# A change to a kernel

A Trainium2 kernel in Tile. Each change is traced through the code before it is run; then its result is given, and at the end why.

## The inputs

From the reference program:

~~~python
D_MODEL = 2048
BATCH = 1
SEQ = 512
DEPTH = 1
CHUNK = 64
HEAD_DIM = 128
N_HEADS_SB = 8
N_HEADS_FOX = 8
W_SB = N_HEADS_SB * HEAD_DIM
W_FOX = N_HEADS_FOX * HEAD_DIM
MIX_WIDTH = W_SB + W_FOX
IN_COLS = 3 * W_SB + 3 * W_FOX + N_HEADS_FOX
D_FF = 4 * D_MODEL
Q_BLOCK = 128
EPS = 1e-6
kernel_name = "hybrid_stickbreaking_fox_block"
_drawn_inputs = setup_inputs
def setup_inputs(seed: int = 0) -> dict:
    key = jax.random.key(seed)
    ks = jax.random.split(key, 12)
    f32 = jnp.float32
    x = jax.random.normal(ks[0], (BATCH, SEQ, D_MODEL), f32)
    g_attn = 1.0 + 0.05 * jax.random.normal(ks[1], (DEPTH, D_MODEL), f32)
    w_in = jax.random.normal(ks[2], (DEPTH, D_MODEL, IN_COLS), f32) * D_MODEL ** -0.5
    b_f = jax.random.uniform(ks[3], (DEPTH, N_HEADS_FOX), f32, 1.0, 4.0)
    g_out_sb = 1.0 + 0.05 * jax.random.normal(ks[4], (DEPTH, W_SB), f32)
    g_out_fox = 1.0 + 0.05 * jax.random.normal(ks[5], (DEPTH, W_FOX), f32)
    w_out = jax.random.normal(ks[6], (DEPTH, MIX_WIDTH, D_MODEL), f32) * MIX_WIDTH ** -0.5
    g_mlp = 1.0 + 0.05 * jax.random.normal(ks[7], (DEPTH, D_MODEL), f32)
    w_up = jax.random.normal(ks[8], (DEPTH, D_MODEL, D_FF), f32) * D_MODEL ** -0.5
    w_down = jax.random.normal(ks[9], (DEPTH, D_FF, D_MODEL), f32) * D_FF ** -0.5
    g_final = 1.0 + 0.05 * jax.random.normal(ks[10], (D_MODEL,), f32)
    return {"x": x, "g_attn": g_attn, "w_in": w_in, "b_f": b_f,
            "g_out_sb": g_out_sb, "g_out_fox": g_out_fox, "w_out": w_out,
            "g_mlp": g_mlp, "w_up": w_up, "w_down": w_down, "g_final": g_final}
def setup_inputs(seed=0):
    import zlib
    import numpy as np
    out = dict(_drawn_inputs(seed))
    spreads = {}
    factors = {}
    for name, (base, spread) in spreads.items():
        noise = np.random.default_rng([zlib.crc32(name.encode()), seed]).standard_normal(out[name].shape)
        drawn = base * np.exp(spread * noise) if base else spread * noise
        out[name] = __import__('jax').numpy.asarray(drawn.astype(out[name].dtype))
    for name, factor in factors.items():
        out[name] = (out[name] * factor).astype(out[name].dtype)
    return out
~~~

## The kernel

This version passes the check below.

~~~python
from contextlib import ExitStack
import concourse.bass as bass
import concourse.tile as tile
from concourse import mybir
from concourse._compat import with_exitstack
from concourse.masks import make_identity
F32 = mybir.dt.float32
F32R = mybir.dt.float32r
AF = mybir.ActivationFunctionType
ALU = mybir.AluOpType
PSUM = bass.MemoryType.PSUM
P = 128
NT = 512
TB = NT // P
D = 2048
KC = D // P
NH = 8
DFF = 4 * D
EPS = 1e-6
SCALE = P ** -0.5
NEG = -1.0e30
WSB = NH * P
O1 = 6 * WSB
NU = DFF // P // 2
OFF_Q = [896, 1024, 512, 0]
OFF_T = [0, 512, 1024, 896]
@with_exitstack
def block_kernel(ctx, tc, x, g_attn, w_in, b_f, g_out_sb, g_out_fox, w_out, g_mlp, w_up, w_down, g_final, y):
    nc = tc.nc
    pe, act, dve, pool, sp = nc.tensor, nc.scalar, nc.vector, nc.gpsimd, nc.sync
    x = x[0]
    y = y[0]
    w_in, w_out, w_up, w_down = w_in[0], w_out[0], w_up[0], w_down[0]
    cp = ctx.enter_context(tc.tile_pool(name="const", bufs=1))
    wp = ctx.enter_context(tc.tile_pool(name="w", bufs=3))
    cp.tile([P, 96], F32, name="pad0")
    pad = ctx.enter_context(tc.tile_pool(name="pad", bufs=1, side="right"))
    pad.tile([P, 120], F32, name="pad2")
    up_cm = tc.tile_pool(name="u", bufs=1, side="right")
    up = up_cm.__enter__()
    dp = ctx.enter_context(tc.tile_pool(name="dp", bufs=1, space=bass.MemoryType.DRAM))
    acc_cm = tc.tile_pool(name="acc", bufs=4, space=PSUM)
    acc = acc_cm.__enter__()
    lows = [None]
    def split(hi, lo, src, scale=None):
        if scale is None:
            ins = act.copy(hi, src)
            lows[0] = dve.tensor_tensor(lo, src, hi.bitcast(F32), op=ALU.subtract)
        else:
            ins = act.mul(hi, src, scale)
            dve.scalar_tensor_tensor(lo, src, scale, hi.bitcast(F32), op0=ALU.mult, op1=ALU.subtract)
        return ins
    more_parts, turn = [], [0]
    def hi_lo(n):
        turn[0] += 1
        i = turn[0] % (3 + len(more_parts))
        if i >= 3:
            return [w[:, :n] for w in more_parts[i - 3]()]
        return [wp.tile([P, 2 * NT], F32R, tag=f"w{c}", name=f"w{c}")[:, :n] for c in "hl"]
    def load_w(src, a, b):
        raw = wp.tile([P, a, b], F32, tag="wraw", name="wraw")
        src = src if isinstance(src, list) else [src]
        for i, r in enumerate(src):
            n = b // len(src)
            sp.dma_start(raw[:, :, i * n:(i + 1) * n], r)
        out = []
        per = min(a, 2 * NT // b)
        for i in range(0, a, per):
            hi, lo = (w.rearrange("p (a b) -> p a b", a=per) for w in hi_lo(per * b))
            split(hi, lo, raw[:, i:i + per, :])
            out += [(hi[:, j, :], lo[:, j, :]) for j in range(per)]
        return out
    def mm3(out, sh, sl, mh, ml, first, last):
        pe.matmul(out, sh, mh, start=first, stop=False, skip_group_check=True)
        pe.matmul(out, sh, ml, start=False, stop=False, skip_group_check=True)
        pe.matmul(out, sl, mh, start=False, stop=last, skip_group_check=True)
    def rsqrt(out, v, a, b):
        act.activation(a, v, AF.Ln)
        act.activation(a, a, AF.Exp, scale=-0.5)
        dve.scalar_tensor_tensor(b, a, -0.5, v, op0=ALU.mult, op1=ALU.mult)
        dve.tensor_tensor(b, b, a, op=ALU.mult)
        dve.scalar_tensor_tensor(out, b, 1.5, a, op0=ALU.add, op1=ALU.mult)
    def row_rstd(ss, name):
        v = cp.tile([P, TB], F32, name=name + "v")
        dve.tensor_reduce(v, ss, axis=mybir.AxisListType.X, op=ALU.add)
        dve.tensor_scalar(v, v, 1.0 / D, EPS, op0=ALU.mult, op1=ALU.add)
        a = cp.tile([P, TB], F32, name=name + "a")
        b = cp.tile([P, TB], F32, name=name + "b")
        rsqrt(v, v, a, b)
        return v
    def along_free(trp, r, wide):
        for t in range(TB):
            dve.tensor_copy(wide[:, t * P:(t + 1) * P], r[:, t:t + 1].to_broadcast([P, P]))
        ps = trp.tile([P, NT], F32, tag="tr", name="trb")
        for t in range(TB):
            pe.transpose(ps[:, t * P:(t + 1) * P], wide[:, t * P:(t + 1) * P], ident)
        return ps
    def u_tile(c):
        return tuple(up.tile([P, NT], F32R, tag=f"u{p}{c}", name=f"u{p}") for p in "hl")
    ident = cp.tile([P, P], F32, name="ident")
    make_identity(nc, ident)
    g_rows = cp.tile([KC, P], F32, name="g_rows")
    act.dma_start(g_rows, g_attn[0].rearrange("(h p) -> h p", p=P))
    act.preload_act_table_set("natural_log_exp_and_others")
    g_in = cp.tile([P, KC], F32, name="g_in")
    g_rest = cp.tile([P, KC + 2 * NH], F32, name="g_rest")
    g_up, g_sb, g_fx = g_rest[:, :KC], g_rest[:, KC:KC + NH], g_rest[:, KC + NH:]
    bf = cp.tile([P, NH], F32, name="bf")
    cp.tile([P, 16], F32, name="pad1")
    ss1 = cp.tile([P, TB, 4], F32, name="ss1")[:, :, :2]
    ss2 = cp.tile([P, TB, 4], F32, name="ss2")
    ss3 = cp.tile([P, TB, 4], F32, name="ss3")
    mixp_cm = tc.tile_pool(name="mix", bufs=1, side="right")
    mixp = mixp_cm.__enter__()
    mixed = mixp.tile([P, 2 * NH, NT], F32, name="mixed")
    with (
        tc.tile_pool(name="hp", bufs=1) as hp,
        tc.tile_pool(name="att", bufs=1, side="right") as at,
    ):
        utri = at.tile([P, P], F32R, name="utri")
        onesr = at.tile([P, P], F32R, name="onesr")
        hH = hp.tile([P, KC, NT], F32R, name="hH")
        hL = hp.tile([P, KC, NT], F32R, name="hL")
        xq = x.rearrange("(t p) c -> p t c", p=P)
        def transpose_x(k, trp):
            c, i = divmod(k, 4)
            ps = trp.tile([P, NT], F32, tag="tr", name="tr")
            for t in range(TB):
                pe.transpose(ps[:, t * P:(t + 1) * P], mixed[:, 4 * c + t, i * P:(i + 1) * P], ident)
            return split(hH[:, k, :], hL[:, k, :], ps, g_in[:, k:k + 1])
        def accumulate_v(c0, m, steps, prepare=None, more=None):
            per = NT // m
            banks = [acc.tile([P, NT], F32, tag="acc", name="accv") for _ in range(2 if more is not None else TB // per)]
            if more is not None:
                banks += [more.tile([P, NT], F32, tag="more", name="accm") for _ in range(2)]
            ps = [banks[t // per][:, t % per * m:(t % per + 1) * m] for t in range(TB)]
            k1 = 0
            for step in steps:
                k0, k1 = k1, k1 + step
                if prepare is not None:
                    prepare(k0, step)
                w = load_w([w_in[k0 * P:(k0 + step) * P, c:c + m // len(c0)].rearrange("(a p) c -> p a c", p=P) for c in c0],
                           step, m)
                for t in range(TB):
                    ts = slice(t * P, (t + 1) * P)
                    for i in range(step):
                        k = k0 + i
                        mm3(ps[t], hH[:, k, ts], hL[:, k, ts], *w[i], k == 0 and t % per == 0, k == KC - 1)
            return ps
        def take_v(ps, pairs=1):
            vs = [tuple(at.tile([P, TB, 2 * P], F32R, tag=f"v{c}", name=f"v{c}", bufs=3) for c in "hl") for _ in range(pairs)]
            for t in range(TB):
                for i, (vh, vl) in enumerate(vs):
                    split(vh[:, t, :], vl[:, t, :], ps[t][:, i * 2 * P:(i + 1) * 2 * P], r1[:, t:t + 1])
            return vs
        def project_q(c0, c, rb):
            ps = acc.tile([P, NT], F32, tag="acc", name="accq")
            step = 8
            for k0 in range(0, KC, step):
                w = load_w(w_in[k0 * P:(k0 + step) * P, c0:c0 + P].rearrange("(a p) c -> p a c", p=P), step, P)
                for i in range(step):
                    k = k0 + i
                    mm3(ps, *w[i], hH[:, k, :], hL[:, k, :], k == 0, k == KC - 1)
            f = at.tile([P, NT], F32, tag="uh4", name="qf")
            dve.tensor_tensor(f, ps, rb, op=ALU.mult)
            hi, lo = u_tile(c)
            split(hi, lo, f)
            return hi, lo
        def wide(name, dt=F32):
            return at.tile([P, 1280], dt, tag=name, name=name)
        def scores(q, k):
            s = atp.tile([P, 1536], F32, tag="s", name="s")
            for i in (3, 2, 0, 1):
                n = (i + 1) * P
                qs = slice(i * P, (i + 1) * P)
                mm3(s[:, OFF_Q[i]:OFF_Q[i] + n], q[0][:, qs], q[1][:, qs], k[0][:, :n], k[1][:, :n], i != 0, True)
            return s[:, :1280]
        def rows(w):
            return [w[:, OFF_Q[i]:OFF_Q[i] + (i + 1) * P] for i in range(TB)]
        def causal(w, op, fill):
            for d, n in ((w[:, P:1280].rearrange("p (a b) -> p a b", b=384)[:, :, 256:], 3), (w[:, 896:1024], 1)):
                pool.affine_select(out=d, in_=d, compare_op=op, fill=fill, base=0,
                                   pattern=[[0, n], [-1, P]] if n > 1 else [[-1, P]], channel_multiplier=1)
        def weigh(h, v, hc, w, gv, left=2):
            pt = atp.tile([P, 1536], F32, tag="s", name="pt")
            with ExitStack() as after:
                for i in range(TB)[::-1]:
                    for j in range(i + 1):
                        ins = pe.transpose(pt[:, OFF_T[j] + (i - j) * P:OFF_T[j] + (i - j + 1) * P],
                                           w[:, OFF_Q[i] + j * P:OFF_Q[i] + (j + 1) * P], ident)
                        if (i, j) == (TB - 1, 0):
                            after.enter_context(tc.issue_after(ins.ins))
            ph, pl = wide("ph", F32R), wide("pl", F32R)
            split(ph, pl, pt[:, :1280])
            hs = slice(hc * P, (hc + 1) * P)
            if left == 0:
                oq = atp.tile([P, 1536], F32, tag="s", name="oq")
                o, q = oq[:, :NT], oq[:, NT:2 * NT]
            else:
                o, q = atp.tile([P, NT], F32, tag="o", name="o"), None
            for j in range(TB):
                n = NT - j * P
                js = slice(OFF_T[j], OFF_T[j] + n)
                mm3(o[:, j * P:], v[0][:, j, hs], v[1][:, j, hs], ph[:, js], pl[:, js], j == 0, j == TB - 1)
            if left == 0:
                os_, ra = (at.tile([P, NT], F32, name=f"{c}_last") for c in ("os", "ra"))
            else:
                os_ = at.tile([P, NT], F32, tag="ul4", name="os")
                ra = at.tile([P, NT], F32, tag="uh5", name="ra")
            if left == 1:
                n1 = at.tile([P, 2 * NT], F32, tag="vh", name="n1", bufs=3)
                n2 = at.tile([P, 2 * NT], F32R, tag="vl", name="n2", bufs=3)
            else:
                n1, n2 = wide("ph"), wide("pl", F32R)
            sq, va = n1[:, :NT], n1[:, NT:2 * NT]
            sh, sl = n2[:, :NT], n2[:, NT:2 * NT]
            act.copy(os_, o)
            dve.tensor_tensor(sq, os_, os_, op=ALU.mult)
            split(sh, sl, sq)
            if q is None:
                q = atp.tile([P, NT], F32, tag="o", name="ssq")
            pe.matmul(q, onesr, sh, start=True, stop=False)
            pe.matmul(q, onesr, sl, start=False, stop=True)
            dve.tensor_scalar(va, q, 1.0 / P, EPS, op0=ALU.mult, op1=ALU.add)
            rsqrt(va, va, ra, sq)
            dve.scalar_tensor_tensor(mixed[:, h, :], os_, gv, va, op0=ALU.mult, op1=ALU.mult)
        def attend_sb(h, v, hc, q, k):
            s = scores(q, k)
            w = wide("w")
            act.activation(w, s, AF.Abs)
            act.activation(w, w, AF.Exp, scale=-1.0)
            act.activation(w, w, AF.Ln, bias=1.0)
            dve.scalar_tensor_tensor(w, s, 0.0, w, op0=ALU.max, op1=ALU.add)
            causal(w, ALU.is_gt, 0.0)
            for r in rows(w):
                dve.tensor_tensor_scan(r[:, ::-1], r[:, ::-1], r[:, ::-1], 0.0, op0=ALU.add, op1=ALU.max)
            dve.tensor_tensor(w, s, w, op=ALU.subtract)
            act.activation(w, w, AF.Exp)
            causal(w, ALU.is_gt, 0.0)
            weigh(h, v, hc, w, g_sb[:, h:h + 1], NH - 1 - h)
        def attend_fox(h, v, hc, q, k):
            ck = atp.tile([P, NT], F32, tag="o", name="ck")
            pe.matmul(ck, nsel[:, h, :], ckT, start=True, stop=True)
            cb = at.tile([P, NT], F32, tag="ul5", name="cb")
            act.copy(cb, ck)
            s = scores(q, k)
            w = wide("w")
            for i, r in enumerate(rows(s)):
                dve.scalar_tensor_tensor(rows(w)[i], r, cq[:, i, h:h + 1], cb[:, :(i + 1) * P], op0=ALU.add, op1=ALU.add)
            causal(w, ALU.is_ge, NEG)
            ml = at.tile([P, P], F32, tag="ml", name="ml")
            mx, l = ml[:, :TB], ml[:, 16:16 + TB]
            for i, r in enumerate(rows(w)):
                dve.tensor_reduce(mx[:, i:i + 1], r, axis=mybir.AxisListType.X, op=ALU.max)
            dve.tensor_scalar(mx, mx, -1.0, None, op0=ALU.mult)
            for i, r in enumerate(rows(w)):
                act.activation(r, r, AF.Exp, bias=mx[:, i:i + 1], accum_out=l[:, i:i + 1])
            dve.reciprocal(l, l)
            for i, r in enumerate(rows(w)):
                dve.tensor_scalar(r, r, l[:, i:i + 1], None, op0=ALU.mult)
            weigh(NH + h, v, hc, w, g_fx[:, h:h + 1])
        o0 = 3 * WSB
        order = [NH + h for h in (6, 7, 0, 1, 2, 3, 4, 5)] + list(range(NH))
        def v_columns(h):
            return 2 * WSB + h * P if h < NH else o0 + 2 * WSB + (h - NH) * P
        with tc.tile_pool(name="tr0", bufs=2, space=PSUM) as trp:
            def columns(out, v, n):
                ps = trp.tile([P, NT], F32, tag="tr", name="trg")
                pe.transpose(ps[:, :n], v, ident[:n, :n])
                dve.tensor_copy(out, ps[:, :n])
            def column_vectors(out, *rows):
                n = sum(r.shape[0] for r in rows)
                v = at.tile([n, P], F32, tag="rows", name="rows")
                i = 0
                for r in rows:
                    act.dma_start(v[i:i + r.shape[0], :], r)
                    i += r.shape[0]
                columns(out, v, n)
            X_AT = {0: 1, 1: 1, 2: 2, 4: 2, 6: 2, 8: 4, 12: 4}
            xb = mixed.rearrange("p (c t) n -> p c t n", t=TB)
            def prepare(k, step):
                if k in X_AT:
                    c, i = divmod(k, 4)
                    sp.dma_start(mixed[:, 4 * c:4 * c + 4, i * P:(i + X_AT[k]) * P], xq[:, :, k * P:(k + X_AT[k]) * P])
                if k == 0:
                    columns(g_in, g_rows, KC)
                for j in range(k, k + step):
                    last = transpose_x(j, trp)
                    if j >= KC // 2:
                        for t in range(TB):
                            for c in (0, 2):
                                if j == (KC // 2 + t if c == 0 else KC - 1):
                                    with tc.issue_after(last.ins):
                                        junk = wide("ph")[:, :2 * NT].rearrange("p (a b) -> p a b", a=2)
                                        act.activation(junk, xb[:, c:c + 2, t, :], AF.Square,
                                                       accum_out=ss1[:, t, c // 2:c // 2 + 1])
            ps = accumulate_v([v_columns(order[0])], 2 * P + NH, [1, 1] + [2] * 7, prepare, trp)
            column_vectors(g_rest, *(g[0].rearrange("(h p) -> h p", p=P) for g in (g_mlp, g_out_sb, g_out_fox)))
            act.dma_start(bf, b_f.to_broadcast([P, NH]))
            r1 = row_rstd(ss1, "r1")
            psr = along_free(trp, r1, at.tile([P, NT], F32, tag="uh4", name="rw"))
            rb = at.tile([P, NT], F32, name="rb")
            rbq = at.tile([P, NT], F32, name="rbq")
            act.copy(rb, psr)
            act.mul(rbq, psr, SCALE)
            s = at.tile([P, P], F32, tag="uh5", name="tri")
            pool.memset(s, 0.0)
            pool.affine_select(out=s, in_=s, compare_op=ALU.is_gt, fill=1.0, base=0, pattern=[[-1, P]], channel_multiplier=1)
            dve.tensor_copy(utri, s)
            one = at.tile([P, P], F32, tag="ul5", name="one")
            pool.memset(one, 1.0)
            dve.tensor_copy(onesr, one)
            nsel = at.tile([P, NH, P], F32R, name="nsel")
            sel = wide("w")[:, :NH * P].rearrange("p (a b) -> p a b", a=NH)
            pool.memset(sel, 0.0)
            for shift in (0, NH):
                pool.affine_select(out=sel, in_=sel, compare_op=ALU.not_equal, fill=-1.0, base=-shift,
                                   pattern=[[-1, NH], [0, P]], channel_multiplier=1)
            dve.tensor_copy(nsel, sel)
        with tc.tile_pool(name="attp", bufs=1, space=PSUM) as atp:
            fl = at.tile([P, TB, NH], F32, name="fl")
            chl = at.tile([P, TB, P], F32, name="chl")
            pool.memset(chl, 0.0)
            cr = at.tile([P, TB, NH], F32R, name="cr")
            cq = at.tile([P, TB, NH], F32, name="cq")
            lf = at.tile([P, TB, 2 * NH], F32R, name="lf")
            fe = at.tile([P, TB, NH], F32, name="fe")
            for t in range(TB):
                dve.scalar_tensor_tensor(fl[:, t, :], ps[t][:, 2 * P:], r1[:, t:t + 1], bf, op0=ALU.mult, op1=ALU.add)
            vs = take_v(ps)
            act.activation(fe, fl, AF.Abs)
            act.activation(fe, fe, AF.Exp, scale=-1.0)
            act.activation(fe, fe, AF.Ln, bias=1.0)
            dve.scalar_tensor_tensor(fl, fl, 0.0, fe, op0=ALU.min, op1=ALU.subtract)
            split(lf[:, :, :NH], lf[:, :, NH:], fl)
            cps = atp.tile([P, TB, 2 * NH], F32, tag="o", name="cps")
            for t in range(TB):
                for i in range(t + 1):
                    pe.matmul(cps[:, t, :], utri if i == t else onesr, lf[:, i, :], start=(t == 0 and i == 0),
                              stop=(i == t), skip_group_check=True)
            act.copy(cq, cps[:, :, :NH])
            dve.tensor_tensor(cq, cq, cps[:, :, NH:], op=ALU.add)
            act.copy(cr, cq)
            dve.tensor_copy(chl[:, :, :NH], cr.bitcast(F32))
            dve.tensor_tensor(chl[:, :, NH:2 * NH], cq, cr.bitcast(F32), op=ALU.subtract)
            cT = atp.tile([P, NT], F32, tag="o", name="cT")
            for t in range(TB):
                pe.transpose(cT[:, t * P:(t + 1) * P], chl[:, t, :], ident)
            ckT = at.tile([P, NT], F32R, name="ckT")
            act.copy(ckT, cT)
            for n in range(0, 2 * NH, 2):
                def project(i):
                    h = order[n + i]
                    e = (o0 if h >= NH else 0) + h % NH * P
                    return project_q(e, 2 * i, rbq), project_q(e + WSB, 2 * i + 1, rb)
                def attend(i, qk):
                    h = order[n + i]
                    with tc.high_priority():
                        (attend_fox if h >= NH else attend_sb)(h % NH, v, i, *qk)
                qk = [project(0), project(1)]
                if n == 2 * NH - 2:
                    vs = take_v(accumulate_v([v_columns(order[n])], 2 * P, [4] * 4))
                elif n % 4 == 2:
                    c = [v_columns(order[n + i]) for i in (0, 2)]
                    vs = take_v(accumulate_v(c[:1] if c[1] == c[0] + 2 * P else c, 4 * P, [2] * 8), 2)
                v = vs.pop(0)
                for i in range(2):
                    attend(i, qk[i])
    form = ctx.enter_context(tc.tile_pool(name="form", bufs=1, reuse_waits="tile"))
    F = {p: tuple(form.tile([P, KC // 2, 2 * P], F32R, tag=f"f{c}{p}", name=f"f{c}{p}") for c in "hl") for p in range(1, 8)}
    sm = ctx.enter_context(tc.tile_pool(name="sm", bufs=2, reuse_waits="tile"))
    xp_cm = tc.tile_pool(name="xp", bufs=1, reuse_waits="tile")
    xp = xp_cm.__enter__()
    trp_cm = tc.tile_pool(name="tr1", bufs=4, space=PSUM, reuse_waits="tile")
    trp = trp_cm.__enter__()
    xd = [dp.tile([P, TB, NT], F32, name=f"xd{n}") for n in range(4)]
    def a_form(p, c, out, s=None, sums=False):
        a11, a21, a12, a22 = (c[:, :, i, j:j + 2 * P] for i in range(2) for j in (0, 2 * P))
        s = a22 if s is None else s
        if p == 5:
            dve.tensor_tensor(s, a21, a22, op=ALU.subtract if sums else ALU.add)
        if p == 6:
            dve.tensor_tensor(s, s, a11, op=ALU.subtract)
        if p == 7:
            dve.tensor_tensor(a21, a11, a21, op=ALU.subtract)
        if p == 3:
            dve.tensor_tensor(a12, a12, s, op=ALU.add if sums else ALU.subtract)
        split(*out, {1: a11, 2: a12, 5: s, 6: s, 4: a22, 7: a21, 3: a12}[p])
    A_ORDER = (1, 4, 5, 6, 2, 7, 3)
    for n in range(4):
        ns = slice(n * NT, (n + 1) * NT)
        ps = [acc.tile([P, NT], F32, tag="acc", name="acco") for _ in range(TB)]
        x2 = xp.tile([P, TB, NT], F32, tag="x2", name="x2")
        for k0 in range(0, 2 * NH, 2):
            e0 = order[k0]
            w = load_w(w_out[e0 * P:(e0 + 2) * P, ns].rearrange("(a p) c -> p a c", p=P), 2, NT)
            ms = []
            for i in range(2):
                ms.append(u_tile((k0 + i) % 4))
                split(*ms[i], mixed[:, e0 + i, :])
            if k0 == 4:
                sp.dma_start(x2, xq[:, :, ns])
            for t in range(TB):
                ts = slice(t * P, (t + 1) * P)
                for i in range(2):
                    mm3(ps[t], ms[i][0][:, ts], ms[i][1][:, ts], *w[i], k0 + i == 0, k0 + i == 2 * NH - 1)
        for t in range(TB):
            dve.tensor_tensor(x2[:, t, :], x2[:, t, :], ps[t], op=ALU.add)
        hr = xp.tile([P, 2, 2, NT], F32, tag="hr", name="hr")
        for i in range(4):
            tr = trp.tile([P, NT], F32, tag="tr", name="tr1")
            for t in ((TB - 1, *range(TB - 1)) if n < 3 else range(TB)):
                with ExitStack() as after:
                    if n < 3 and (i, t) != (0, TB - 1):
                        after.enter_context(tc.issue_after(first_turn.ins))
                    turn_ = pe.transpose(tr[:, t * P:(t + 1) * P], x2[:, t, i * P:(i + 1) * P], ident)
                if i == 0 and t == TB - 1:
                    first_turn = turn_
            k = 4 * n + i
            act.mul(hr[:, i // 2, i % 2, :], tr, g_up[:, k:k + 1])
        sp.dma_start(xd[n], x2)
        s12 = xp.tile([P, 2, 2 * P], F32, tag="s12", name="s12")
        for p in (1, 5, 6, 2, 7, 4, 3):
            if n == 3 and p == 4:
                break
            a_form(p, hr, [f[:, 2 * n:2 * n + 2, :] for f in F[p]], s12, True)
        for t in range(TB):
            junk = xp.tile([P, NT], F32, tag="junk", name="junk")
            act.activation(junk, x2[:, t, :], AF.Square, accum_out=ss2[:, t, n:n + 1])
    mixp_cm.__exit__(None, None, None)
    up_cm.__exit__(None, None, None)
    trp_cm.__exit__(None, None, None)
    acc_cm.__exit__(None, None, None)
    rw = ctx.enter_context(tc.tile_pool(name="rw", bufs=5, side="right", reuse_waits="tile"))
    ups_cm = tc.tile_pool(name="ups", bufs=2, space=PSUM, reuse_waits="tile")
    ups = ups_cm.__enter__()
    mps_cm = tc.tile_pool(name="mps", bufs=1, space=PSUM, side="right", reuse_waits="tile")
    mps = mps_cm.__enter__()
    M1 = [mps.tile([P, 2, NT], F32, name="m1_0")]
    GROUPS = [(0, 3), (3, 3)] + [(u, 4) for u in range(6, NU - 2, 4)]
    ufd, at_unit = {}, {}
    for u0, n in GROUPS:
        ufd[u0, n] = {p: dp.tile([P, 2, n, 2 * P], F32, name=f"ufd{p}_{u0}") for p in range(1, 8)}
        for j in range(n):
            at_unit[u0 + j] = (u0, n), j
    usd = [dp.tile([P, 2, 2, NT], F32, name=f"usd{u}") for u in range(2)]
    def add_dma(out, src):
        for h in (slice(0, KC // 4), slice(KC // 4, KC // 2)):
            pool.dma_start(out[:, h, :], src[:, h, :], accum_op=ALU.add)
    class Unit:
        def __init__(self, u):
            self.u = u
            cols = slice(2 * u * P, 2 * (u + 1) * P)
            rows_ = w_up.rearrange("(a i p) f -> i p a f", i=2, p=P)
            self.w12 = rows_[0][:, :, (2 * u + 1) * P:2 * (u + 1) * P]
            if u == 0:
                self.b = [[wp.tile([P, KC // 2, P], F32, tag="wraw", name="wq") for _ in range(2)] for _ in range(1)]
                for j in range(2):
                    sp.dma_start(self.b[0][j], rows_[0][:, :, j * P:(j + 1) * P])
            else:
                self.b = []
            for i in range(len(self.b), 2):
                raw = rw.tile([P, KC // 2, 2 * P], F32, tag="rw", name="wu")
                sp.dma_start(raw, rows_[i][:, :, cols])
                self.b.append([raw[:, :, j * P:(j + 1) * P] for j in range(2)])
            self.A, self.B, self.C = (ups.tile([P, NT], F32, tag=c, name=f"ps{c}")[:, :2 * P] for c in "abc")
        def product(self, p):
            if p == 2:
                if self.u % 2 == 0:
                    hidden[0] = sg[0].tile([P, 2, 2, NT], F32, tag="c", name="c", bufs=2)
                self.pair = hidden[0]
                self.c = hidden[0][:, self.u % 2]
            (b11, b12), (b21, b22) = self.b
            if p == 5:
                add_dma(b11, self.w12)
            if p == 6:
                dve.tensor_tensor(b11, b22, b11, op=ALU.add)
            if p == 4:
                dve.tensor_tensor(b21, b21, b11, op=ALU.add)
            if p == 7:
                add_dma(b12, b22)
            hi, lo = (w.rearrange("p (a b) -> p a b", b=P) for w in hi_lo(2 * NT))
            split(hi, lo, {1: b11, 2: b21, 5: b11, 6: b11, 4: b21, 7: b12, 3: b22}[p])
            ps = {1: self.A, 6: self.A, 7: self.A, 4: self.A, 2: self.B, 5: self.C, 3: self.C}[p]
            for a in range(KC // 2):
                mm3(ps, hi[:, a, :], lo[:, a, :], F[p][0][:, a, :], F[p][1][:, a, :], a == 0 and p in (1, 2, 5), a == KC // 2 - 1)
            t1, t2 = slice(0, 2 * P), slice(2 * P, NT)
            if p in (1, 6, 7):
                self.m = sm.tile([P, 2 * P], F32, tag="m6" if p == 6 else "m", name=f"s{p}", bufs=2 if p == 6 else 1)
                act.copy(self.m, self.A)
                if p == 6:
                    self.m6 = self.m
                if p == 1:
                    self.m1 = self.m
            if p == 7:
                dve.tensor_tensor(self.c[:, 1, t2], self.C, self.m, op=ALU.subtract)
            if p == 2:
                dve.tensor_tensor(self.c[:, 0, t1], self.m1, self.B, op=ALU.add)
            if p == 4:
                act.copy(self.c[:, 0, t2], self.A)
            if p == 3:
                dve.tensor_tensor(self.c[:, 1, t1], self.C, self.m6, op=ALU.subtract)
                act.activation(self.c, self.c, AF.Relu)
                act.activation(self.c, self.c, AF.Square)
    def store_form(p, c, u):
        st = wp.tile([P, 2, 2, 2 * P], F32R, tag="wraw", name="st")
        a_form(p, c, (st[:, 0], st[:, 1]))
        (g0, j0), (g1, j1) = (at_unit[u + i] for i in range(2))
        if g0 == g1:
            sp.dma_start(ufd[g0][p][:, :, j0:j0 + 2, :], st.bitcast(F32))
        else:
            for i, (g, j) in enumerate(((g0, j0), (g1, j1))):
                sp.dma_start(ufd[g][p][:, :, j, :], st[:, :, i, :].bitcast(F32))
    def store_last(u, h):
        st = wp.tile([P, 2, NT], F32R, tag="wraw", name="su")
        split(st[:, 0], st[:, 1], hidden[0][:, u, h])
        sp.dma_start(usd[u][:, :, h, :], st.bitcast(F32))
    ORDER = (1, 5, 2, 6, 3, 7, 4)
    UF_AT = dict(zip(ORDER, (1, 5, 6, 2, 7, 4, 3)))
    SUM_AT = dict(zip(ORDER[1:], (1, 5, 6, 2, 7, 4)))
    QUADS = [[2, 3], [4, 7]]
    M, uf = {}, {}
    def x2(t, n):
        return M[QUADS[t // 2][n // 2]][:, t % 2, n % 2, :]
    def load_uf(p, group):
        uf[p] = form.tile([P, 2, group[1], 2 * P], F32R, tag=f"fh{UF_AT[p]}", name=f"uf{p}")
        sp.dma_start(uf[p].bitcast(F32), ufd[group][p])
    def load_b(group, db):
        u0, n = group
        rows_ = w_down[2 * u0 * P:2 * (u0 + n) * P].rearrange("(u s p) c -> s p u c", s=2, p=P)
        b = []
        for s in range(2):
            for j in range(2):
                t_ = rw.tile([P, n, NT], F32, tag="rw", name="wd")
                c0 = j * 2 * NT + db * NT
                sp.dma_start(t_, rows_[s][:, :, c0:c0 + NT])
                b.append(t_)
        return b
    def second(p, b, db, n, first):
        b11, b12, b21, b22 = b
        if p == 5:
            dve.tensor_tensor(b11, b12, b11, op=ALU.subtract)
        if p == 6:
            dve.tensor_tensor(b11, b22, b11, op=ALU.subtract)
        if p == 4:
            dve.tensor_tensor(b21, b21, b11, op=ALU.subtract)
        if p == 7:
            dve.tensor_tensor(b12, b22, b12, op=ALU.subtract)
        src = {1: b11, 2: b21, 5: b11, 6: b11, 4: b21, 7: b12, 3: b22}[p]
        ps = M1[db] if p == 1 else dps.tile([P, 2, NT], F32, tag="dps", name="accd")
        for u0 in range(0, n, 2):
            m = min(2, n - u0)
            hi, lo = (w.rearrange("p (a b) -> p a b", a=m) for w in hi_lo(m * NT))
            split(hi, lo, src[:, u0:u0 + m, :])
            for t in range(2):
                ts = slice(t * P, (t + 1) * P)
                for u in range(m):
                    mm3(ps[:, t, :], uf[p][:, 0, u0 + u, ts], uf[p][:, 1, u0 + u, ts], hi[:, u, :], lo[:, u, :],
                        u0 + u == 0 and (first or p != 1), u0 + u == n - 1)
        if p == 1:
            return
        if first:
            if p not in M:
                M[p] = form.tile([P, 2, 2, NT], F32, tag=f"fl{SUM_AT[p]}", name=f"m{p}")
            act.copy(M[p][:, :, db, :], ps)
        else:
            dve.tensor_tensor(M[p][:, :, db, :], M[p][:, :, db, :], ps, op=ALU.add)
    def add_residual(p, db):
        t0, j = {2: (0, 0), 3: (0, 1), 4: (1, 0), 7: (1, 1)}[p]
        r = wp.tile([P, 2, NT], F32, tag="wraw", name="xr")
        sp.dma_start(r, xd[2 * j + db][:, 2 * t0:2 * t0 + 2, :])
        for t in range(2):
            act.mul(r[:, t], r[:, t], v2[:, 2 * t0 + t:2 * t0 + t + 1])
        dve.tensor_tensor(M[p][:, :, db, :], M[p][:, :, db, :], r, op=ALU.add)
        if p == 7:
            dve.tensor_tensor(M[4][:, :, db, :], M[4][:, :, db, :], r, op=ALU.subtract)
    v2 = cp.tile([P, TB], F32, name="v2")
    dve.tensor_reduce(v2, ss2, axis=mybir.AxisListType.X, op=ALU.add)
    dve.tensor_scalar(v2, v2, 1.0 / D, EPS, op0=ALU.mult, op1=ALU.add)
    ev = cp.tile([P, TB], F32, name="ev")
    dve.scalar_tensor_tensor(ev, v2, EPS, v2, op0=ALU.mult, op1=ALU.mult)
    def parts_at(pool_, tag):
        t_ = pool_.tile([P, 2, 2 * NT], F32R, tag=tag, name="wx")
        return [t_[:, 0], t_[:, 1]]
    hidden = {}
    todo, sg = [], []
    old = None
    for u in range(NU + 1):
        new = Unit(u) if u < NU else None
        if u == NU - 1:
            for p in ORDER:
                load_uf(p, GROUPS[0])
            b_first = load_b(GROUPS[0], 0)
        if new is None:
            second(1, b_first, 0, GROUPS[0][1], True)
        for i, (who, p) in enumerate(((new, 1), (old, 4), (new, 5), (new, 6), (old, 3), (new, 2), (new, 7))):
            if who is None:
                continue
            who.product(p)
            if u == 0 and p == 6:
                for q in (4, 3):
                    a_form(q, hr, [f[:, 6:, :] for f in F[q]], s12, True)
                xp_cm.__exit__(None, None, None)
                hx = ctx.enter_context(tc.tile_pool(name="hx", bufs=1, reuse_waits="tile"))
                more_parts.append(lambda: parts_at(hx, "hx"))
                sg_cm = tc.tile_pool(name="sg", bufs=1, reuse_waits="tile")
                sg.append(sg_cm.__enter__())
            if todo and i in (0, 2, 4, 5):
                store_form(*todo.pop(0))
            if p == 3 and who.u % 2 == 1 and who.u < NU - 2:
                todo += [(q, who.pair, who.u - 1) for q in A_ORDER]
        old = new
    ups_cm.__exit__(None, None, None)
    mps2_cm = tc.tile_pool(name="mps2", bufs=1, space=PSUM, side="right", reuse_waits="tile")
    M1.append(mps2_cm.__enter__().tile([P, 2, NT], F32, name="m1_1"))
    dps_cm = tc.tile_pool(name="dps", bufs=2, space=PSUM, reuse_waits="tile")
    dps = dps_cm.__enter__()
    more_parts.append(lambda: parts_at(form, "fl3"))
    ws, us = {}, [None, None]
    def last_weights(n, at_):
        raw = rw.tile([P, 4, NT], F32, tag="rw", name="wl")
        f = 2 * (NU - 2)
        sp.dma_start(raw, w_down[f * P:(f + 4) * P, n * NT:(n + 1) * NT].rearrange("(a p) c -> p a c", p=P))
        for u in range(2):
            t_ = at_[u]([P, 2, 2, NT], f"ws{n}_{u}")
            ws[n, u] = (t_[:, 0], t_[:, 1])
            split(t_[:, 0], t_[:, 1], raw[:, 2 * u:2 * u + 2, :])
    def in_form(p):
        return lambda shape, name: form.tile(shape, F32R, tag=f"fh{UF_AT[p]}", name=name)
    def last_hidden(u, *tiles):
        us[u] = []
        for i in range(2):
            t_ = tiles[i]([P, 2, NT], f"us{u}_{i}")
            sp.dma_start(t_.bitcast(F32), usd[u][:, :, i, :])
            us[u].append((t_[:, 0], t_[:, 1]))
    jobs = [lambda a=a: store_form(*a) for a in todo] + [lambda u=u, h=h: store_last(u, h) for u in range(2) for h in range(2)]
    pieces = [(p, db) for db in range(2) for p in (2, 3, 7, 4)]
    spare = None
    for g, group in enumerate(GROUPS):
        last = g == len(GROUPS) - 1
        for db in range(2):
            if last and db == 1:
                in_w = lambda shape, name: wp.tile(shape, F32R, tag="wraw", name=name)
                last_hidden(0, in_w, in_w)
                last_weights(0, [lambda shape, name, i=i: spare.tile(shape, F32R, name=name) for i in range(2)])
            b = b_first if g + db == 0 else load_b(group, db)
            for i, p in enumerate(ORDER):
                if g + db + i:
                    second(p, b, db, group[1], g == 0)
                if db == 1 and not last:
                    load_uf(p, GROUPS[g + 1])
                if g == 1 and jobs and i % 2 == 0:
                    jobs.pop(0)()
                if g > 1 and pieces and i == 2:
                    add_residual(*pieces.pop(0))
        if g == 1:
            sg_cm.__exit__(None, None, None)
            spare = ctx.enter_context(tc.tile_pool(name="spare", bufs=1, reuse_waits="tile"))
    last_low = lows[0]
    both = form.tile([P, 2, 2, NT], F32R, tag=f"fh{UF_AT[1]}", name="us1")
    last_hidden(1, *(lambda shape, name, i=i: both[:, i] for i in range(2)))
    def closing(db, *sums):
        for o, a, b_ in sums:
            dve.tensor_tensor(*(M1[db] if i == 1 else M[i][:, :, db, :] for i in (o, a, b_)), op=ALU.add)
    def last_product(t, n, pool_, tag):
        ts = slice(t * P, (t + 1) * P)
        ps = pool_.tile([P, NT], F32, tag=tag, name="acce")
        for i in range(4):
            wh, wl = ws[n, i // 2]
            mm3(ps, *(h[:, ts] for h in us[i // 2][i % 2]), wh[:, i % 2, :], wl[:, i % 2, :], i == 0, i == 3)
        ins = dve.tensor_tensor(x2(t, n), x2(t, n), ps, op=ALU.add)
        junk = spare.tile([P, NT], F32, tag="junk", name="junk3")
        act.activation(junk, x2(t, n), AF.Square, accum_out=ss3[:, t, n:n + 1])
        if (t, n) != (TB - 1, 3):
            pool.tensor_tensor(x2(t, n), x2(t, n), gf[:, n * NT:(n + 1) * NT], op=ALU.mult)
        return ins
    def last_row(t):
        v, a, b_ = (cp.tile([P, 1], F32, name=f"{c}3{t}") for c in "vab")
        dve.tensor_reduce(v, ss3[:, t, :], axis=mybir.AxisListType.X, op=ALU.add)
        dve.tensor_scalar(v, v, 1.0 / D, ev[:, t:t + 1], op0=ALU.mult, op1=ALU.add)
        act.activation(a, v, AF.Ln)
        act.activation(a, a, AF.Exp, scale=-0.5)
        dve.tensor_scalar(b_, a, v, a, op0=ALU.mult, op1=ALU.mult)
        dve.tensor_scalar(b_, b_, -0.5, 1.5, op0=ALU.mult, op1=ALU.add)
        dve.tensor_scalar(v, b_, a, None, op0=ALU.mult)
        rows_ = y[t * P:(t + 1) * P]
        if t < TB - 1:
            for i, q in enumerate((sp, act)):
                m = M[QUADS[t // 2][i]][:, t % 2]
                if t < 2:
                    act.mul(m, m, v)
                else:
                    dve.tensor_scalar(m, m, v, None, op0=ALU.mult)
                q.dma_start(rows_[:, i * 2 * NT:(i + 1) * 2 * NT].rearrange("p (a b) -> p a b", a=2), m)
        else:
            act.mul(x2(t, 0), x2(t, 0), v)
            dve.scalar_tensor_tensor(x2(t, 3), x2(t, 3), v, gf[:, 3 * NT:], op0=ALU.mult, op1=ALU.mult)
            act.mul(x2(t, 1), x2(t, 1), v)
            dve.tensor_scalar(x2(t, 2), x2(t, 2), v, None, op0=ALU.mult)
            for n, q in ((0, sp), (3, act), (2, sp), (1, act)):
                q.dma_start(rows_[:, n * NT:(n + 1) * NT], x2(t, n))
    with tc.issue_after(last_low.ins):
        last_weights(1, [in_form(5), in_form(2)])
        for db in range(2):
            closing(db, (2, 2, 1), (6, 6, 1))
        for n in (2, 3):
            closing(n - 2, (3, 3, 6), (3, 3, 5))
            last_weights(n, [in_form(6), in_form(3)] if n == 2 else [in_form(7), in_form(4)])
    dps_cm.__exit__(None, None, None)
    mps2_cm.__exit__(None, None, None)
    mps_cm.__exit__(None, None, None)
    tps = ctx.enter_context(tc.tile_pool(name="tps", bufs=4, space=PSUM, reuse_waits="tile"))
    acc = ctx.enter_context(tc.tile_pool(name="acc2", bufs=4, space=PSUM, reuse_waits="tile"))
    gf = form.tile([P, D], F32, tag="fl3", name="gf")
    sp.dma_start(gf, g_final.unsqueeze(0).to_broadcast([P, D]))
    banks = [(tps, "tps"), (acc, "acc")]
    for n in range(4):
        for t in range(2):
            last_product(t, n, *banks[n % 2])
    for db in range(2):
        closing(db, (7, 7, 6), (4, 4, 7), (7, 7, 5))
    for t in range(2):
        last_row(t)
    for t in range(2, TB):
        for n in range(4):
            ins = last_product(t, n, *banks[n % 2])
        with tc.issue_after(ins.ins):
            last_row(t)
_INS = ["x", "g_attn", "w_in", "b_f", "g_out_sb", "g_out_fox", "w_out", "g_mlp", "w_up", "w_down", "g_final"]
_OUTS = [((1, 512, 2048), "float32")]
def kernel(**inputs):
    import numpy as _np
    import concourse.bacc as _bacc
    import concourse.tile as _tile
    from concourse import mybir as _mybir
    from concourse.bass_utils import run_bass_kernel_spmd as _run
    nc = _bacc.Bacc("TRN2", target_bir_lowering=False, num_devices=1, dynamic_dma_scratch_size=2048)
    arrays, args = {}, []
    for name in _INS:
        a = _np.ascontiguousarray(inputs[name])
        arrays[f"in_{name}_dram"] = a
        args.append(nc.dram_tensor(f"in_{name}_dram", a.shape, _mybir.dt.from_np(a.dtype), kind="ExternalInput").ap())
    for i, (shape, dtype) in enumerate(_OUTS):
        dt = _mybir.dt.from_np(_np.dtype(dtype))
        args.append(nc.dram_tensor(f"out_{i}_dram", shape, dt, kind="ExternalOutput").ap())
    with _tile.TileContext(nc, schedule_with_timeline_sim=True) as tc:
        block_kernel(tc, *args)
    r = _run(nc, [arrays], core_ids=[0])
    got = tuple(r.results[0][f"out_{i}_dram"] for i in range(len(_OUTS)))
    return got[0]
~~~

## The check

Each version is built for the chip and then run in the instruction-level simulator with its race detector on. The run must end, and the outputs must be finite and agree with the reference within bounds. A version can fail by a data race, a semaphore race, a deadlock, NaN or inf, wrong values, a read of memory that it has not written, or a refusal by the build. The simulator fills memory that was never written with NaN and refuses most reads of bytes that still belong to an earlier tile. Tile gives a tile its slot at its first write; tiles of one tag take their slots in the order in which the code first writes them, while other ready work may be reordered; a deadlock over slots is found when the kernel is built.

## Change 1, to the kernel above

~~~diff
--- before.py
+++ after.py
@@ -367,7 +367,10 @@
                 for i in range(2):
                     attend(i, qk[i])
     form = ctx.enter_context(tc.tile_pool(name="form", bufs=1, reuse_waits="tile"))
-    F = {p: tuple(form.tile([P, KC // 2, 2 * P], F32R, tag=f"f{c}{p}", name=f"f{c}{p}") for c in "hl") for p in range(1, 8)}
+    F = {p: tuple(form.tile([P, KC // 4, 2, 2 * P], F32R, tag=f"f{c}{p}", name=f"f{c}{p}") for c in "hl") for p in range(1, 8)}
+    def form_parts(p, n):
+        pair = F[p][n // 2][:, 2 * (n % 2):2 * (n % 2) + 2]
+        return pair[:, :, 0, :], pair[:, :, 1, :]
     sm = ctx.enter_context(tc.tile_pool(name="sm", bufs=2, reuse_waits="tile"))
     xp_cm = tc.tile_pool(name="xp", bufs=1, reuse_waits="tile")
     xp = xp_cm.__enter__()
@@ -423,15 +426,15 @@
         for p in (1, 5, 6, 2, 7, 4, 3):
             if n == 3 and p == 4:
                 break
-            a_form(p, hr, [f[:, 2 * n:2 * n + 2, :] for f in F[p]], s12, True)
+            a_form(p, hr, form_parts(p, n), s12, True)
         for t in range(TB):
-            junk = xp.tile([P, NT], F32, tag="junk", name="junk")
-            act.activation(junk, x2[:, t, :], AF.Square, accum_out=ss2[:, t, n:n + 1])
+            act.activation(x2[:, t, :], x2[:, t, :], AF.Square, accum_out=ss2[:, t, n:n + 1])
     mixp_cm.__exit__(None, None, None)
     up_cm.__exit__(None, None, None)
     trp_cm.__exit__(None, None, None)
     acc_cm.__exit__(None, None, None)
     rw = ctx.enter_context(tc.tile_pool(name="rw", bufs=5, side="right", reuse_waits="tile"))
+    sr = ctx.enter_context(tc.tile_pool(name="sr", bufs=2, side="right", reuse_waits="tile"))
     ups_cm = tc.tile_pool(name="ups", bufs=2, space=PSUM, reuse_waits="tile")
     ups = ups_cm.__enter__()
     mps_cm = tc.tile_pool(name="mps", bufs=1, space=PSUM, side="right", reuse_waits="tile")
@@ -463,7 +466,7 @@
                 raw = rw.tile([P, KC // 2, 2 * P], F32, tag="rw", name="wu")
                 sp.dma_start(raw, rows_[i][:, :, cols])
                 self.b.append([raw[:, :, j * P:(j + 1) * P] for j in range(2)])
-            self.A, self.B, self.C = (ups.tile([P, NT], F32, tag=c, name=f"ps{c}")[:, :2 * P] for c in "abc")
+            self.A, self.B, self.C = (ups.tile([P, NT], F32, tag=c, name=f"ps{c}") for c in "abc")
         def product(self, p):
             if p == 2:
                 if self.u % 2 == 0:
@@ -483,23 +486,31 @@
             split(hi, lo, {1: b11, 2: b21, 5: b11, 6: b11, 4: b21, 7: b12, 3: b22}[p])
             ps = {1: self.A, 6: self.A, 7: self.A, 4: self.A, 2: self.B, 5: self.C, 3: self.C}[p]
             for a in range(KC // 2):
-                mm3(ps, hi[:, a, :], lo[:, a, :], F[p][0][:, a, :], F[p][1][:, a, :], a == 0 and p in (1, 2, 5), a == KC // 2 - 1)
+                both = F[p][a // 4][:, a % 4].rearrange("p s c -> p (s c)")
+                pe.matmul(ps, hi[:, a, :], both, start=a == 0 and p in (1, 2, 5), stop=False, skip_group_check=True)
+                pe.matmul(ps[:, :2 * P], lo[:, a, :], both[:, :2 * P], start=False, stop=a == KC // 2 - 1, skip_group_check=True)
             t1, t2 = slice(0, 2 * P), slice(2 * P, NT)
             if p in (1, 6, 7):
-                self.m = sm.tile([P, 2 * P], F32, tag="m6" if p == 6 else "m", name=f"s{p}", bufs=2 if p == 6 else 1)
+                self.m = (sr if p == 6 else sm).tile([P, NT], F32, tag="m", name=f"s{p}", bufs=2 if p == 6 else 1)
                 act.copy(self.m, self.A)
                 if p == 6:
                     self.m6 = self.m
                 if p == 1:
                     self.m1 = self.m
+            def sums(out, m):
+                dve.tensor_tensor(out, m[:, t1], m[:, t2], op=ALU.add)
             if p == 7:
-                dve.tensor_tensor(self.c[:, 1, t2], self.C, self.m, op=ALU.subtract)
+                dve.tensor_tensor(self.m, self.C, self.m, op=ALU.subtract)
+                sums(self.c[:, 1, t2], self.m)
             if p == 2:
-                dve.tensor_tensor(self.c[:, 0, t1], self.m1, self.B, op=ALU.add)
+                dve.tensor_tensor(self.m1, self.m1, self.B, op=ALU.add)
+                sums(self.c[:, 0, t1], self.m1)
             if p == 4:
-                act.copy(self.c[:, 0, t2], self.A)
+                act.copy(self.c[:, 0, t2], self.A[:, t1])
+                dve.tensor_tensor(self.c[:, 0, t2], self.c[:, 0, t2], self.A[:, t2], op=ALU.add)
             if p == 3:
-                dve.tensor_tensor(self.c[:, 1, t1], self.C, self.m6, op=ALU.subtract)
+                dve.tensor_tensor(self.m6, self.C, self.m6, op=ALU.subtract)
+                sums(self.c[:, 1, t1], self.m6)
                 act.activation(self.c, self.c, AF.Relu)
                 act.activation(self.c, self.c, AF.Square)
     def store_form(p, c, u):
@@ -599,7 +610,7 @@
             who.product(p)
             if u == 0 and p == 6:
                 for q in (4, 3):
-                    a_form(q, hr, [f[:, 6:, :] for f in F[q]], s12, True)
+                    a_form(q, hr, form_parts(q, 3), s12, True)
                 xp_cm.__exit__(None, None, None)
                 hx = ctx.enter_context(tc.tile_pool(name="hx", bufs=1, reuse_waits="tile"))
                 more_parts.append(lambda: parts_at(hx, "hx"))
~~~

### Trace

1. The diff, hunk by hunk.
 - `F[p]` becomes two `[P, 4, 2, 256]` tiles under the old tags `fh{p}`, `fl{p}`. `form_parts(p, n)` returns the hi and lo halves for two chunks.
 - The n loop writes through `form_parts`. The xp `junk` tile is gone and the Square is done in place on `x2`.
 - A new pool `sr`, bufs 2, right side, lives in `ctx` to the end.
 - PSUM tiles A, B, C are used over 512 columns instead of 256.
 - `product` issues two matmuls per chunk instead of three. The `m` tiles grow to `[P, 512]`, and m6 moves to `sr`.
 - The combinations gain an addition of the two column halves.
 - The late a_form for q = 4, 3 uses `form_parts(q, 3)`.

2. Indices of F. For n=0, `F[p][0][:, 0:2]`; n=1, `F[p][0][:, 2:4]`; n=2, `F[p][1][:, 0:2]`; n=3, `F[p][1][:, 2:4]`. The reader takes `F[p][a // 4][:, a % 4]`: a=0 is tile 0 row 0, a=5 is tile 1 row 1 (chunk 5 = n 2, second), a=7 is tile 1 row 3. Both maps agree. Each half has shape `[P, 2, 256]`, equal to `a11 = c[:, :, 0, 0:256]`. Is any chunk read unwritten? For p = 4 and 3, n=3 breaks before p=4, but 3 comes after 4 in the tuple, so both lack n=3. The u=0, p=6 branch writes exactly these, and the product 4 of unit 0 comes at u=1. Every byte has a writer.

3. Arithmetic. `both` is hi|lo over 512 adjacent fp32 columns, one 2 KiB bank. The first matmul gives hi·Fhi in columns 0–255 and hi·Flo in 256–511; the second adds lo·Fhi into 0–255. The sum of the halves is the old three-term product. Does `start` do harm? Only the first full-width matmul at a=0 for p in (1, 2, 5) has it, and by the Trainium skill's PSUM page it clears the whole bank's bits in the written quadrants; the narrower matmul follows it without the flag. Later products 6, 7, 4 on A accumulate in both halves, as wanted. Values hold.

4. Combinations. p=7: m = C − A copy, then halves are added into `c[:, 1, t2]`. p=2: m1 + B, halves added. p=4: `act.copy` of A's first half, then `dve.tensor_tensor` with `A[:, t2]`. p=3: C − m6, halves added. Does any VectorE operation take two PSUM inputs? Each has one PSUM input and one SBUF input, and `sums` reads SBUF only. The skill's PSUM page allows one. In-place outputs are equal in address to the input, same dtype. Legal.

5. Slots of `m`. Trip u: new 1 takes sm `m` (bufs 1); new 6 takes an `sr` slot while the old unit's m6 may hold the other; old 3 frees the old m6; new 2 ends m1; new 7 takes sm `m` again, and its last reader is in the same product. At u+1, new 1 takes it next. The sequence of first writes is 1, 7, 1, 7, each after the prior tile's last reader in code order. Two m6 tiles at most are live. There is no cycle over slots.

6. In-place Square on `x2`. After the residual addition, the readers of x2 are the transposes, `sp.dma_start(xd[n], x2)` and the Square itself. Does the overwrite reach DRAM? The DMA precedes the write in code, so Tile records a write-after-read dependency and ACT waits for it. Later residuals come from `xd`. It closes there.

7. Reuse of `fh`/`fl` by `uf`, `M`, `fl3`. F[p][0] is last read in the last unit's product p, as was the hi tile; F[p][1] likewise. The load order 1, 5, 6, 2, 7, 4, 3 is unchanged. All slots remain 8 KiB. Nothing new waits.

8. SBUF space, since growth lands on a kernel whose pools are nearly full. Fixed in bytes per partition: const 384+512+512+64+128+32+64+3·64 (ss) +3·32+2·32+12·32 = 2432; right pad 480; together 2912. `wp`: wh, wl, wraw, each 4096 × 3 = 36864. `form`: 14 × 8192 = 114688.

9. The limit. The SBUF page gives 224 KiB active less the DMA descriptor scratch; the kernel asks for 2048 of scratch, leaving about 229376 − 2048 = 227328 if that number is per partition, as the page's 16 KiB is. Check on the passing code in the w_out phase: 2912 + 36864 + 114688 + u 16384 + mixed 32768 + old sm 3072 + old xp (8192+8192+2048+2048 = 20480) = 227168. It fits, consistent with that limit. After the change, that phase shrinks by 1024 + 2048 to 224096.

10. The unit phase after the change: 2912 + 36864 + 114688 + sm 2048 + hx 8192 + sg 16384 + rw 5·8192 = 40960 + sr 2·2048 = 4096, giving 226144. It fits with about 1,000 left.

11. The phase after g == 1: `sg` closes and `spare` opens. `spare` holds `ws0_0`, `ws0_1`, each `[P, 2, 2, 512]` = 8192, and `junk` 2048: 18432. Could the two ws tiles share a slot? Both are needed by one `last_product`, so they cannot. `sr` was entered in `ctx` and stays open, although its last reader was product 3 of unit 31; `rw`, `hx`, `sm` stay too. Sum: 226144 − 16384 + 18432 = 228192. That exceeds 227328 by 864 bytes. Before the change the same phase held 228192 − 4096 + 1024 = 225120, which fitted.

12. Is the excess removed by looser counting? Without 32-byte padding of the 17 small const tiles, 416 bytes go (5 of 16 B save 80, 12 of 4 B save 336), leaving 227776, still 448 over. Only a scratch that is not per partition would let it fit.

13. Weighing. The arithmetic, flags, slots and dependencies all close. The one fault found is the late phase's space: `sr` on the right and `spare` on the left need 228192 bytes against 227328, met when the kernel is built and before any run. The remaining uncertainty is how the builder counts the scratch. The forecast is a refusal by the build for lack of space.

Verdict before the run: the build refuses it (chance of passing: 30 in 100).

### Result

The version was refused by the build.

~~~text
ValueError: Not enough space for pool "spare" with 18 kb per partition, max_allocated=0 in MemoryType.SB. There was 17 kb per partition left
  Pool allocated at kernel.py:669
  line 758, in kernel: block_kernel(tc, *args)
~~~

## Trying a fix

Step 11 found it: "spare" is the message's 18 kb pool (18432 bytes), and its 17 kb left matches 18432 − 864 = 17568 to within a few hundred bytes. The 4096 bytes of `sr` must be released first; its last reader, product 3, precedes `ups_cm.__exit__`.

~~~diff
--- before.py
+++ after.py
@@ -435,5 +435,6 @@
     acc_cm.__exit__(None, None, None)
     rw = ctx.enter_context(tc.tile_pool(name="rw", bufs=5, side="right", reuse_waits="tile"))
-    sr = ctx.enter_context(tc.tile_pool(name="sr", bufs=2, side="right", reuse_waits="tile"))
+    sr_scope = ExitStack()
+    sr = sr_scope.enter_context(tc.tile_pool(name="sr", bufs=2, side="right", reuse_waits="tile"))
     ups_cm = tc.tile_pool(name="ups", bufs=2, space=PSUM, reuse_waits="tile")
     ups = ups_cm.__enter__()
@@ -623,4 +624,5 @@
         old = new
     ups_cm.__exit__(None, None, None)
+    sr_scope.close()
     mps2_cm = tc.tile_pool(name="mps2", bufs=1, space=PSUM, side="right", reuse_waits="tile")
     M1.append(mps2_cm.__enter__().tile([P, 2, NT], F32, name="m1_1"))
~~~

Closing `sr` brings the late phase to 228192 − 4096 = 224096 bytes against 227328, so `spare` fits. No SBUF pool opens on the right after `sr`, so the stack order holds. `spare` may reach into the old `sr` bytes, but a tile there waits for the last m6 readers, which come earlier in code. The unit phase is unchanged at 226144. A remaining risk is a fault in the two-matmul product that the refusal hid. Chance of passing: 87 in 100.

The patched version passed the check.

The run confirms that `spare` fits once `sr_scope.close()` releases `sr`, and that the two-matmul product passes the check; the patched version was not run on a chip. The patch cures the fault for the check and keeps the whole change. By the count, `spare` reaches about 1,000 bytes into the old `sr` bytes, so a tile there may wait for the last m6 readers.

## Why change 1 failed

A pool keeps its bytes per partition until it is closed, and one entered through `ctx` keeps them to the end of the kernel, whether or not its tiles are still read. The rule comes from the code and the message; the 224 KiB comes from the Trainium skill's SBUF page. Before the change there was no `sr` and `sm` held 3072 bytes, so about 20,500 were left when `spare` opened.

On a chip. The build refuses this version, so no program exists and nothing reaches a chip.

The trace in hindsight. Step 11 decided it, and the run of the patched version bears it out: with `sr` closed after the unit loop, nothing else in the change is refused. Steps 2 to 7, on the indices, flags, combinations and slots, agree with that pass.

The refusal settles step 12's doubt about the scratch. If the 2048 bytes were not taken per partition, about 19,500 bytes would have been left and `spare` would have fitted. Whether the small const tiles are padded is not settled by the outcome, since both counts overflow before the repair and both fit after it.

To carry over. When a change adds or enlarges a pool, add up the bytes at every later pool that opens while it is still open, not only in the phase that uses its tiles. Here the phase using `sr` fitted with about 1,000 bytes to spare, and the later `spare` did not.
